# A change to a kernel

A Trainium2 kernel in Tile for eight cores. Each change is traced through the code before it is run; then its result is given, and at the end why.

## The inputs

From the reference program:

~~~python
D_MODEL = 1024
BATCH = 1
SEQ = 1024
DEPTH = 2
GRID_W = 64
CTX_LEN = 256
N_MIXERS = 2
EPS = 1e-6
RET_HEADS = 4
RET_DK = 256
RET_DV = 512
RET_QK = RET_HEADS * RET_DK
RET_V = RET_HEADS * RET_DV
RET_IN = 2 * RET_QK + 2 * RET_V
RET_CHUNK = 128
ROPE_BASE = 10000.0
LRU_WIDTH = 1280
LRU_BLOCKS = 10
LRU_BW = LRU_WIDTH // LRU_BLOCKS
CONV_W = 4
LRU_C = 8.0
N_RET = (DEPTH + 1) // 2
N_LRU = DEPTH // 2
kernel_name = "hybrid_retention_rglru_prefix_dit"
_drawn_inputs = setup_float32
def setup_float32(seed: int = 0) -> dict:
    key = jax.random.key(0)
    ks = jax.random.split(key, 24)
    f32 = jnp.float32
    nrm = lambda k, shape, s: jax.random.normal(k, shape, f32) * s
    x = nrm(ks[0], (BATCH, SEQ, D_MODEL), 1.0)
    c = nrm(ks[1], (BATCH, D_MODEL), 1.0)
    ctx = nrm(ks[2], (BATCH, CTX_LEN, D_MODEL), 1.0)
    c_ctx = nrm(ks[3], (D_MODEL,), 1.0)
    mod_w = nrm(ks[4], (DEPTH, D_MODEL, 3 * D_MODEL), D_MODEL ** -0.5)
    mod_b = nrm(ks[5], (DEPTH, 3 * D_MODEL), 0.02)
    norm_pre = 1.0 + nrm(ks[6], (DEPTH, D_MODEL), 0.02)
    norm_post = 1.0 + nrm(ks[7], (DEPTH, D_MODEL), 0.02)
    ret_w_in = nrm(ks[8], (N_RET, D_MODEL, RET_IN), D_MODEL ** -0.5)
    base = jnp.log1p(-(2.0 ** (-5.0 - jnp.arange(RET_HEADS, dtype=f32))))
    ret_log_decay = base * (1.0 + nrm(ks[9], (N_RET, 2, RET_HEADS), 0.1))
    ret_gn = 1.0 + nrm(ks[10], (N_RET, RET_V), 0.02)
    ret_w_out = nrm(ks[11], (N_RET, RET_V, D_MODEL), RET_V ** -0.5)
    lru_w_in = nrm(ks[12], (N_LRU, D_MODEL, 2 * LRU_WIDTH), D_MODEL ** -0.5)
    lru_conv_w = nrm(ks[13], (N_LRU, CONV_W, LRU_WIDTH), CONV_W ** -0.5)
    lru_conv_b = nrm(ks[14], (N_LRU, LRU_WIDTH), 0.01)
    lru_w_a = nrm(ks[15], (N_LRU, 2, LRU_BLOCKS, LRU_BW, LRU_BW), LRU_BW ** -0.5)
    lru_b_a = nrm(ks[16], (N_LRU, 2, LRU_WIDTH), 0.01)
    lru_w_x = nrm(ks[17], (N_LRU, 2, LRU_BLOCKS, LRU_BW, LRU_BW), LRU_BW ** -0.5)
    lru_b_x = nrm(ks[18], (N_LRU, 2, LRU_WIDTH), 0.01)
    a_pow_c = jax.random.uniform(ks[19], (N_LRU, 2, LRU_WIDTH), f32, 0.9, 0.999)
    a_base = a_pow_c ** (1.0 / LRU_C)
    lru_lambda = jnp.log(a_base) - jnp.log1p(-a_base)
    lru_w_out = nrm(ks[20], (N_LRU, LRU_WIDTH, D_MODEL), LRU_WIDTH ** -0.5)
    return {"x": x, "c": c, "ctx": ctx, "c_ctx": c_ctx,
            "mod_w": mod_w, "mod_b": mod_b, "norm_pre": norm_pre, "norm_post": norm_post,
            "ret_w_in": ret_w_in, "ret_log_decay": ret_log_decay, "ret_gn": ret_gn, "ret_w_out": ret_w_out,
            "lru_w_in": lru_w_in, "lru_conv_w": lru_conv_w, "lru_conv_b": lru_conv_b,
            "lru_w_a": lru_w_a, "lru_b_a": lru_b_a, "lru_w_x": lru_w_x, "lru_b_x": lru_b_x,
            "lru_lambda": lru_lambda, "lru_w_out": lru_w_out}
def setup_float32(seed=0):
    import zlib
    import numpy as np
    out = dict(_drawn_inputs(seed))
    spreads = {}
    factors = {'norm_pre': 2.705,
     'norm_post': 4.145,
     'ret_gn': 15.896,
     'lru_conv_b': 5.751,
     'lru_b_a': 64.0,
     'lru_b_x': 46.96}
    for name, (base, spread) in spreads.items():
        noise = np.random.default_rng([zlib.crc32(name.encode()), seed]).standard_normal(out[name].shape)
        drawn = base * np.exp(spread * noise) if base else spread * noise
        out[name] = __import__('jax').numpy.asarray(drawn.astype(out[name].dtype))
    for name, factor in factors.items():
        out[name] = (out[name] * factor).astype(out[name].dtype)
    return out
def setup_inputs():
    return {k: jnp.asarray(v).astype(jnp.bfloat16) for k, v in setup_float32(0).items()}
~~~

## The kernel

This version passes the check below. Parts that the changes do not touch are left out, as marked.

~~~python
import math
import numpy as np
import ml_dtypes
from concourse import mybir, bass
from concourse.libnrt import (TRN2_NUM_CORES_PER_NODE as NODE, PhysicalAddress,
                              get_dma_mask_from_physical, logical_to_physical_core_id)
from concourse.kernels.custom_comms.operand import DstId, remote_transfer
BF = mybir.dt.bfloat16
F32 = mybir.dt.float32
ALU = mybir.AluOpType
AF = mybir.ActivationFunctionType
C8 = ("core_a", "core_b", "hbm")
G8 = [list(range(8))]
EPS = 1e-6
SHARE = {
    "io": "KVp", "ic": "KVp", "HSX": "CM", "w_0": "KVp", "raw": "mu0", "t1": "mu1", "t2": "w_1", "hA1": "x1",
    "HBs": "xn", "x1t": "xnc", "x2": "junk", "gd": "QT",
    "HS": "SP", "xcv0": "SP",
    "GS": "dm", "aa0": "dm",
    "ON": "dn", "aa2": "dn",
# ... lines 21 to 27 stand in the diff
}
def input_shard_spec():
    return {
        "x": (None, C8, None),
        "ctx": (None, C8, None),
        "mod_w": (None, None, C8),
        "mod_b": (None, C8),
    }
# ... lines 36 to 41 stand in the diff
    ang = np.concatenate([(tok // 64)[:, None] * inv, (tok % 64)[:, None] * inv], -1)
    t = np.zeros((8, 128, 1024 + 128 + 8), np.float64)
    p = np.arange(128)
    for c in range(8):
        qh, q4 = c % 2, c % 4
        a = ang.reshape(8, 2, 64, 128)[:, qh].reshape(512, 128).T
# ... lines 48 to 57 left out
def _perm_table():
    pe = np.zeros((128, 2, 2, 128), np.float32)
    for f in range(2):
        for r in range(8):
            for a_ in range(16):
                pe[32 * (r % 4) + 16 * f + a_, f, r // 4, 16 * r + a_] = 1.0
    return pe.astype(ml_dtypes.bfloat16)
def kernel(tc, ins, outs):
    nc = tc.nc
    V, S, T, P = nc.vector, nc.scalar, nc.tensor, nc.gpsimd
    out = outs[0]
    import contextlib
    es = contextlib.ExitStack()
    with es:
        sbp = es.enter_context(tc.tile_pool(name="sb", bufs=1))
        class SB:
            def tile(self, shape, dt, name):
                return sbp.tile(shape, dt, name=name, tag=SHARE.get(name, name))
# ... lines 76 to 93 stand in the diff
        S.dma_start(out=vec0[16:22, :], in_=ins["mod_b"][:, :].rearrange("l (u p) -> (l u) p", p=128))
        xl = sb.tile([128, 1024], BF, name="xl")
# ... lines 96 to 105 stand in the diff
        ldb = sb.tile([128, 2], F32, name="ldb")
        P.dma_start(out=ldb[:].unsqueeze(2),
                    in_=ins["ret_log_decay"][0][:, bass.ds(head, 1)].partition_broadcast(128))
        ident = sb.tile([128, 128], BF, name="ident")
        P.memset(ident[:], 0.0)
        P.affine_select(out=ident[:], in_=ident[:], compare_op=ALU.not_equal, fill=1.0, base=0,
# ... lines 112 to 117 stand in the diff
        V.memset(qtr[:], 0.25)
        S.activation(out=wk.tile([128, 1], F32, name="warm")[:], in_=epsb[:], func=AF.Tanh)
        win = ins["ret_w_in"][0].rearrange("(k p) n -> p k n", p=128)
        wlin = ins["lru_w_in"][0].rearrange("(k p) n -> p k n", p=128)
        wo0 = ins["ret_w_out"][0].rearrange("(k p) n -> p k n", p=128)
        wo1 = ins["lru_w_out"][0]
        def gate(v):
            tc.keep_in_program_order(P.memset(v, 0.0))
        def wchunk(srcs, name, gated=False):
            t = wp.tile([128, 4096], BF, name=name, tag="w")
# ... lines 128 to 130 left out
            for src in srcs:
                n = src.shape[1] * src.shape[2]
                nc.sync.dma_start(out=t[:, o:o + n].rearrange("p (a b) -> p a b", a=src.shape[1]), in_=src)
                o += n
            return t
        def bcast(pairs, pat, kind="rearrange", after=None):
            dsts = [d for d, _ in pairs]
            with tc.collective(replica_groups=G8, shared_outs=dsts, sems=1) as cc:
                (r,) = cc.sems
                inc = 0
                for d, s_ in pairs:
                    inc += cc.remote_dma_broadcast_einops(d, s_, remote_sem=r, **{kind: pat})
# ... lines 143 to 154 stand in the diff
        actb = sb.tile([128, 8, 2], BF, name="actb")
        V.tensor_scalar(out=actb[:].rearrange("p k v -> p v k"), in0=act0[:], scalar1=0.5, scalar2=None, op0=ALU.mult)
        def mods(l, mw):
            ps = psB([128, 3, 2])
            for u in range(3):
                for k in range(8):
                    T.matmul(out=ps[:, u, :], lhsT=mw[:, k, 128 * u:128 * u + 128], rhs=actb[:, k, :],
                             start=(k == 0), stop=(k == 7))
            m = sb.tile([128, 3, 2], F32, name=f"mod{l}")
            V.tensor_tensor(out=m[:], in0=ps[:], in1=v0[:, 16 + 3 * l:19 + 3 * l].unsqueeze(2).broadcast_to([128, 3, 2]),
                            op=ALU.add)
            M = sb.tile([128, 24, 2], F32, name=f"MOD{l}")
            return M, m
        def mods_send(l, M, m, after=None):
            bcast([(M[:].rearrange("p (r u) v -> p r (u v)", r=8), m[:].rearrange("p u v -> p (u v)"))],
                  "R p f -> S p R f", "repeat", after)
        def mods_fin(l, M):
            a = sb.tile([128, 8, 2], F32, name=f"A{l}")
            V.scalar_tensor_tensor(out=a[:], in0=M[:, 8:16, :], scalar=1.0,
                                   in1=vv[:, 8 * l:8 * l + 8].unsqueeze(2).broadcast_to([128, 8, 2]),
                                   op0=ALU.add, op1=ALU.mult)
            A.append(a)
        A = []
        W = {}
        def ld_v():
            W["kq"] = wchunk([win[:, :, bass.ds(1024 + head * 256, 256)], win[:, :, bass.ds(head * 256, 256)]], "wkq", True)
            W["v"] = wchunk([win[:, :, bass.ds(2048 + head * 512, 512)]], "wv", True)
        M0, m0 = mods(0, mw0)
        mods_send(0, M0, m0, ld_v)
        bst = wk.tile([32, 2, 6], F32, name="bst")
        bag = wk.tile([32, 2], F32, name="bag")
# ... lines 186 to 206 stand in the diff
        V.tensor_scalar(out=xnc[:], in0=xc[:], scalar1=rr[0:32, 1:2], scalar2=None, op0=ALU.mult)
        xT = sb.tile([128, 8, 2, 80], BF, name="xT")
        HS = sb.tile([128, 4, 2, 8, 64], BF, name="HS")
        HSX = sb.tile([128, 4, 2, 8, 16], BF, name="HSX")
        HL = sb.tile([128, 8, 8, 64], BF, name="HL")
        HX = sb.tile([128, 8, 8, 16], BF, name="HX")
        def ld_rest():
            mw1 = sb.tile([128, 8, 384], BF, name="modw1")
            gate(mw1[0:1, 0, 0:1])
            nc.sync.dma_start(out=mw1[:], in_=ins["mod_w"][1].rearrange("(k p) n -> p k n", p=128))
            W["m1"] = mw1
            W["g"] = wchunk([win[:, :, bass.ds(4096 + head * 512, 512)]], "wg", True)
            W["o"] = [wchunk([wo0[:, 4 * i:4 * i + 4, :]], f"wo{i}", True) for i in range(2)]
        def wl(i):
            W.setdefault("l", []).append(wchunk([wlin[:, :, 512 * i:512 * i + 512]], f"wl{i}", True))
        def ld_o():
# ... lines 223 to 229 stand in the diff
                T.transpose(out=ps[:, j, 0:128], in_=xn[:, 128 * k:128 * k + 128], identity=ident[:])
                T.transpose(out=ps[:, j, 128:160], in_=xnc[:, 128 * k:128 * k + 128], identity=ident[0:32, 0:32])
            for j in range(4):
                k = 4 * g + j
                V.tensor_scalar(out=HS[:, 0, :, k, :], in0=ps[:, j, 0:128].rearrange("p (q a) -> p q a", q=2),
                                scalar1=A[0][:, k, 0:1], scalar2=M0[:, k, 0:1], op0=ALU.mult, op1=ALU.add)
                S.activation(out=HSX[:, 0, :, k, :], in_=ps[:, j, 128:160].rearrange("p (q a) -> p q a", q=2),
                             func=AF.Identity, scale=A[0][:, k, 1:2], bias=M0[:, k, 1:2])
# ... lines 238 to 246 stand in the diff
        V.tensor_scalar(out=lg[:], in0=ldb[:], scalar1=-1.0, scalar2=None, op0=ALU.mult)
        V.tensor_tensor(out=lg[:], in0=lg[:], in1=ldb[:], op=ALU.min)
        nlg = sb.tile([128, 2], F32, name="nlg")
        V.tensor_scalar(out=nlg[:], in0=lg[:], scalar1=-1.0, scalar2=None, op0=ALU.mult)
        TM = sb.tile([128, 2, 1024], BF, name="TM")
        io = sb.tile([128, 1024], F32, name="io")
        P.iota(io[:, 0:896].rearrange("p (t r a) -> p t r a", t=4, r=14), pattern=[[16, 4], [128, 14], [1, 16]], base=-768,
               channel_multiplier=0, allow_small_or_imprecise_dtypes=True)
        P.iota(io[:, 896:1024].rearrange("p (r a) -> p r a", r=8), pattern=[[32, 8], [1, 16]], base=0,
               channel_multiplier=0, allow_small_or_imprecise_dtypes=True)
        dm = sb.tile([128, 1280], F32, name="dm")
        dp = sb.tile([128, 1280], F32, name="dp")
        dn = sb.tile([128, 1280], F32, name="dn")
        def mask_o(o):
            for (a_, b_, sc) in ((0, 896, offs[:, o:o + 1]), (896, 1024, offs[:, 2 + o:3 + o])):
                V.tensor_scalar(out=dp[:, a_:b_], in0=io[:, a_:b_], scalar1=sc, scalar2=0.0, op0=ALU.add, op1=ALU.max)
                V.tensor_scalar(out=dn[:, a_:b_], in0=io[:, a_:b_], scalar1=sc, scalar2=0.0, op0=ALU.add, op1=ALU.min)
                V.tensor_scalar(out=dm[:, a_:b_], in0=io[:, a_:b_], scalar1=sc, scalar2=0.0, op0=ALU.add, op1=ALU.is_equal)
            S.activation(out=dp[:, 0:1024], in_=dp[:, 0:1024], func=AF.Exp, scale=lg[:, 0:1])
            S.activation(out=dn[:, 0:1024], in_=dn[:, 0:1024], func=AF.Exp, scale=nlg[:, 1:2])
# ... lines 267 to 279 stand in the diff
        wgb = sb.tile([128, 2, 2, 32], BF, name="wgb")
        for j, nm in enumerate(["lru_w_a", "lru_w_x"]):
            w = ins[nm][0]
            P.dma_start(out=wga[:, j].unsqueeze(2), in_=w[:, bass.ds(pid, 1)].rearrange("d o i j -> i d o j"))
            P.dma_start(out=wgb[:, j].unsqueeze(2),
                        in_=w[:, bass.ds(blkB, 1), :, bass.ds(q4 * 32, 32)].rearrange("d o i j -> i d o j"))
        KVo = sb.tile([128, 3840], BF, name="KVo")
        KVp = sb.tile([128, 3840], BF, name="KVp")
# ... lines 288 to 290 left out
        cosb = tab[:, 0:512].unsqueeze(1).broadcast_to([128, 2, 512])
        sinb = tab[:, 512:1024].unsqueeze(1).broadcast_to([128, 2, 512])
        def qk(wofs, dst, scale):
# ... lines 294 to 300 left out
            for eo in range(2):
                for k in range(8):
                    T.matmul(out=pc[:, eo, :], lhsT=Wt[:, k, eo:256:2], rhs=HX[:, k].rearrange("p r a -> p (r a)"),
                             start=(k == 0), stop=(k == 7))
            raw = sb.tile([128, 2, 512], BF, name="raw")
            for eo in range(2):
                S.activation(out=raw[:, eo, :], in_=pl[eo][:], func=AF.Copy, scale=scale)
            S.activation(out=dst[:, :, 512:640], in_=pc[:], func=AF.Copy, scale=scale)
            t1 = sb.tile([128, 2, 512], BF, name="t1")
            t2 = sb.tile([128, 2, 512], BF, name="t2")
            V.tensor_tensor(out=t1[:], in0=raw[:], in1=cosb, op=ALU.mult)
            V.tensor_tensor(out=t2[:], in0=raw[:], in1=sinb, op=ALU.mult)
# ... lines 313 to 336 stand in the diff
        with tc.collective(replica_groups=G8, shared_outs=[KVp[:]], sems=2) as cc:
            passed = cc.remote_sem_update_broadcast(cc.sems[1]).ins
            for arm in tc.SwitchCoreId([mybir.EngineType.Pool], n=NODE if same else 4 * NODE):
                me = arm.pa.phys
                pd = peers[0 if same else (arm.node_id_4 & 1)][me]
                pa_ = PhysicalAddress.from_phys(pd)
                mask = get_dma_mask_from_physical(me, pd)
                n_eng = bin(mask).count("1")
                cc.remote_dma_fused([remote_transfer(dst_ids=[DstId(rid=pa_.rid, pnc=pa_.pnc)], dma_engine_mask=mask,
                                                     remote_sem=cc.sems[0].sem, src=KVo[:], dst=KVp[:])])
# ... lines 347 to 394 stand in the diff
        GR = sb.tile([128, 8, 4, 80], BF, name="GR")
        pgc = psA([128, 4, 128])
        def silu_gate(ps, n, gdst, sc=None):
            th = wk.tile([128, 512], BF, name="th")
            S.activation(out=th[:, 0:n], in_=ps, func=AF.Tanh, scale=0.5)
            if sc is None:
                V.scalar_tensor_tensor(out=gdst, in0=th[:, 0:n], scalar=1.0, in1=ps, op0=ALU.add, op1=ALU.mult)
            else:
                gq = wk.tile([128, 512], BF, name="gq")
                V.scalar_tensor_tensor(out=gq[:, 0:n], in0=th[:, 0:n], scalar=1.0, in1=ps, op0=ALU.add, op1=ALU.mult)
                V.tensor_scalar(out=gdst, in0=gq[:, 0:n].rearrange("p (r a) -> p r a", r=8), scalar1=sc, scalar2=None, op0=ALU.mult)
# ... lines 406 to 451 left out
        ON = sb.tile([128, 5, 512], BF, name="ON")
        OR = sb.tile([128, 5, 512], BF, name="OR")
# ... lines 454 to 456 left out
        def ret_out(pos, t):
            po = psA([128, 512])
            if t < 4:
                for J in range(10):
                    T.matmul(out=po[:], lhsT=SP[:, J, 128 * t:128 * t + 128], rhs=vview((KVo, KVp)[J // 5])[:, J % 5, :],
                             start=(J == 0), stop=(J == 9))
            else:
                for o in range(2):
                    T.matmul(out=po[:], lhsT=SC[:, o, :], rhs=vview((KVo, KVp)[o])[:, 4, :], start=(o == 0), stop=(o == 1))
            st6 = wk.tile([128, 6], F32, name="st6")
            mv = wk.tile([128, 2], F32, name="mv")
            V.bn_stats(out=st6[:], in_=po[:])
            V.bn_aggr(out=mv[:], in_=st6[:])
            rs = wk.tile([128, 1], F32, name="rs")
            S.activation(out=rs[:], in_=mv[:, 1:2], func=AF.Sqrt, bias=epsb[:])
            V.reciprocal(out=rs[:], in_=rs[:])
            nb = wk.tile([128, 1], F32, name="nb")
            V.tensor_scalar(out=nb[:], in0=mv[:, 0:1], scalar1=rs[:], scalar2=-1.0, op0=ALU.mult, op1=ALU.mult)
            S.activation(out=ON[:, pos, :], in_=po[:], func=AF.Identity, scale=rs[:], bias=nb[:])
        PIECES = ((0, 2, slice(0, 5, 4)), (2, 4, slice(1, 3, 1)), (4, 5, slice(3, 4, 1)))
        order = (0, 4, 1, 2, 3)
# ... lines 478 to 487 stand in the diff
            ps = psB([128, 4, n, 128], BF)
            for e in range(4):
                for pos in range(p0, p1):
                    T.transpose(out=ps[:, e, pos - p0, :], in_=OR[:, pos, 128 * e:128 * e + 128], identity=ident[:])
# ... lines 492 to 505 stand in the diff
            for j in range(4):
                k = 4 * g + j
                T.transpose(out=ps[:, j, 0:128], in_=xl[:, 128 * k:128 * k + 128], identity=ident[:])
                T.transpose(out=ps[:, j, 128:160], in_=xc[:, 128 * k:128 * k + 128], identity=ident[0:32, 0:32])
# ... lines 510 to 524 stand in the diff
        for mp in range(4):
            ps = psA([128, 2, 2, 80])
            for mm in range(2):
                m = 2 * mp + mm
                n = 0
                for e in range(4):
                    for h in range(4):
                        Wt = W["o"][h][:].rearrange("p (k n) -> p k n", k=4)
                        T.matmul(out=ps[:, mm], lhsT=Wt[:, e, 128 * m:128 * m + 128], rhs=gated[:, e, 2 * h:2 * h + 2, :],
# ... lines 534 to 536 left out
            V.tensor_tensor(out=yG[:, 2 * mp:2 * mp + 2, :], in0=ps[:].rearrange("p m q a -> p m (q a)"),
                            in1=GF[:, 2 * mp:2 * mp + 2].rearrange("p m q a -> p m (q a)"), op=ALU.mult)
        def ss_bcast(sq):
            ps = psB([128, 160])
            for m in range(8):
                T.matmul(out=ps[:], lhsT=ones[:], rhs=sq[:, m, :], start=(m == 0), stop=(m == 7))
            r1 = wk.tile([128, 160], F32, name="r1")
            S.activation(out=r1[:], in_=ps[:], func=AF.Sqrt, scale=1.0 / 1024, bias=epsb[:])
            r2 = wk.tile([128, 160], F32, name="r2")
            V.reciprocal(out=r2[:], in_=r1[:])
            r2b = wk.tile([128, 160], BF, name="r2b")
# ... lines 548 to 553 stand in the diff
            sl = slice(4 * kk, 4 * kk + 4)
            V.tensor_tensor(out=yG[:, sl], in0=yG[:, sl], in1=rb[:].unsqueeze(1).broadcast_to([128, 4, 160]), op=ALU.mult)
# ... lines 556 to 561 stand in the diff
        for k in range(8):
            if k % 4 == 0:
                V.tensor_tensor(out=xr1[:, k:k + 4], in0=x1[:, k:k + 4], in1=rb[:].unsqueeze(1).broadcast_to([128, 4, 160]), op=ALU.mult)
            V.tensor_scalar(out=h1[:, k, :, 0:64], in0=xr1v[:, k, :, 0:64], scalar1=A[1][:, k, 0:1],
                            scalar2=M1[:, k, 0:1], op0=ALU.mult, op1=ALU.add)
            S.activation(out=h1[:, k, :, 64:80], in_=xr1v[:, k, :, 64:80], func=AF.Identity, scale=A[1][:, k, 1:2],
                         bias=M1[:, k, 1:2])
# ... lines 569 to 613 left out
        def conv(b):
            xc_ = sb.tile([128, 1536], BF, name=f"xcv{b}")
            bias = sAB[:, b, 4:5]
            for c in (2, 0, 1):
                n = 512 if c < 2 else 256
                ps = psA([128, 512])
                src = xpl[b][:, 512 * c:512 * c + 515] if c < 2 else xpc[b][:, 0:259]
# ... lines 621 to 639 left out
        def gates(u):
# ... lines 641 to 643 left out
            for ax in range(2):
                dst = ta[u] if ax == 0 else tx[u]
                bias = hb[:, u, ax:ax + 1]
# ... lines 647 to 696 left out
        V.tensor_tensor_scan(out=hB[0:64], data0=aa[2][0:64], data1=w_[2][0:64], initial=0.0, op0=ALU.mult, op1=ALU.add)
        pc = psB([128, 1])
        T.matmul(out=pc[64:128, :], lhsT=ident[0:64, 0:64], rhs=hB[0:64, 639:640], start=True, stop=True,
                 tile_position=(0, 64))
# ... lines 701 to 703 left out
        V.tensor_copy(out=ini[64:128], in_=pc[64:128, :])
        V.tensor_tensor_scan(out=hB[64:128], data0=aa[2][64:128], data1=w_[2][64:128], initial=ini[64:128], op0=ALU.mult, op1=ALU.add)
        gates(1)
        decay(1)
        V.tensor_tensor_scan(out=hA[0][:], data0=aa[0][:], data1=w_[0][:], initial=0.0, op0=ALU.mult, op1=ALU.add)
# ... lines 709 to 712 left out
        ph = [psB([128, 512]) for _ in range(2)]
# ... lines 714 to 725 left out
        ps = psB([128, 2, 128])
# ... lines 727 to 729 left out
        S.copy(out=gsp[:], in_=ps[:])
        x1t = sb.tile([128, 1024], BF, name="x1t")
        ps = psB([128, 1024], BF)
# ... lines 733 to 736 left out
        S.copy(out=x1t[:], in_=ps[:])
        Gb = sb.tile([128, 8], BF, name="Gb")
        V.tensor_copy(out=Gb[:], in_=Gt[:, 1, :, 0])
        G1 = sb.tile([128, 1024], F32, name="G1")
        for g in range(2):
            ps = psB([128, 512])
            for j in range(4):
                k = 4 * g + j
                T.matmul(out=ps[:, 128 * j:128 * j + 128], lhsT=Gb[:, k:k + 1].broadcast_to([128, 128]), rhs=ident[:],
                         start=True, stop=True)
            S.copy(out=G1[:, 512 * g:512 * g + 512], in_=ps[:])
        fin(1)
        V.tensor_tensor_scan(out=hA[1][:, ::-1], data0=aa[1][:, ::-1], data1=w_[1][:, ::-1], initial=0.0,
                             op0=ALU.mult, op1=ALU.add)
        HA = sb.tile([128, 1024], BF, name="HA")
# ... lines 752 to 757 stand in the diff
        V.scalar_tensor_tensor(out=gd[:, 0:8, :].rearrange("p a b -> p (a b)"), in0=OA[:].rearrange("p a b -> p (a b)"),
                               scalar=0.5, in1=gs1[:, 0:8, :].rearrange("p a b -> p (a b)"), op0=ALU.mult, op1=ALU.mult)
        sq2 = sb.tile([128, 2], F32, name="sq2")
        ys = []
        for nh in range(2):
            ps = psA([128, 512])
            order = [8, 9] + list(range(8))
            for n, kt in enumerate(order):
                if kt < 8:
                    rhs = W1[kt // 4][:].rearrange("p (k n) -> p k n", k=4)[:, kt % 4, 512 * nh:512 * nh + 512]
                else:
                    rhs = W1[2][:, 1024 * (kt - 8) + 512 * nh:1024 * (kt - 8) + 512 * nh + 512]
                T.matmul(out=ps[:], lhsT=gd[:, kt, :], rhs=rhs, start=(n == 0), stop=(n == 9))
            S.activation(out=junk[:, 512 * nh:512 * nh + 512], in_=ps[:], func=AF.Square, accum_out=sq2[:, nh:nh + 1])
            ys.append(ps)
        r3 = sb.tile([128, 1], F32, name="r3")
        V.tensor_tensor(out=r3[:], in0=sq2[:, 0:1], in1=sq2[:, 1:2], op=ALU.add)
        S.activation(out=r3[:], in_=r3[:], func=AF.Sqrt, scale=1.0 / 1024, bias=epsb[:])
# ... lines 776 to 785 stand in the diff
~~~

## The check

Each version is built for the chip and then run in the instruction-level simulator with its race detector on. The run must end, and the outputs must be finite and agree with the reference within bounds. A version can fail by a data race, a semaphore race, a deadlock, NaN or inf, wrong values, a read of memory that it has not written, or a refusal by the build. The simulator fills memory that was never written with NaN and refuses most reads of bytes that still belong to an earlier tile. Tile gives a tile its slot at its first write; tiles of one tag take their slots in the order in which the code first writes them, while other ready work may be reordered; a deadlock over slots is found when the kernel is built.

## Change 1, to the kernel above

~~~diff
--- before.py
+++ after.py
@@ -21,7 +21,7 @@
     "OR": "dp", "aa1": "dp",
     "modw1": "modw0", "ta0": "modw0",
     "GR": "HL", "G1": "HL",
-    "GF": "KVo", "ta1": "KVo",
+    "GF": "modw0", "ta1": "KVo",
     "gated": "KVp", "x2f": "KVp",
     "tx0": "yG", "xr1": "yG", "tx1": "sqy", "sq1": "sqy", "ta2": "QT", "tx2": "CM", "xo": "HX", "hA0": "xT",
     "xcv1": "TM", "XA": "xn", "XB": "xnc", "HA": "xl", "OA": "xc",
@@ -36,6 +36,14 @@
 def _pair_peers(node4):
     ph = [logical_to_physical_core_id(g, node4, trn_type="TRN2") for g in range(NODE)]
     return {ph[g]: ph[g ^ 1] for g in range(NODE)}
+def _roots(node4):
+    ph = [logical_to_physical_core_id(g, node4, trn_type="TRN2") for g in range(NODE)]
+    d = {}
+    for g in range(NODE):
+        first = g - g % 8
+        total = sum(bin(get_dma_mask_from_physical(ph[q], ph[first])).count("1") for q in range(first, first + 8))
+        d[ph[g]] = (g % 8, ph[first], total)
+    return d
 def _core_tables():
     inv = (10000.0 ** (-np.arange(64, dtype=np.float64) / 64))
     tok = np.arange(1024)
@@ -76,18 +84,18 @@
         sb = SB()
         wk = es.enter_context(tc.tile_pool(name="wk", bufs=2))
         wp = es.enter_context(tc.tile_pool(name="wp", bufs=8))
-        pa = es.enter_context(tc.tile_pool(name="pa", bufs=5, space=bass.MemoryType.PSUM))
+        pa = es.enter_context(tc.tile_pool(name="pa", bufs=4, space=bass.MemoryType.PSUM))
         pb = es.enter_context(tc.tile_pool(name="pb", bufs=3, space=bass.MemoryType.PSUM))
         def psA(shape, dt=F32, name="psa"):
             return pa.tile(shape, dt, name=name, tag="a")
         def psB(shape, dt=F32, name="psb"):
             return pb.tile(shape, dt, name=name, tag="b")
+        pw = es.enter_context(tc.tile_pool(name="pw", bufs=1, space=bass.MemoryType.PSUM))
         pid = nc.partition_id()
         head = pid // 2
         ET = mybir.EngineType
         es.enter_context(tc.manual_schedule(engines={ET.PE, ET.Activation, ET.DVE, ET.SP}))
         mw0 = sb.tile([128, 8, 384], BF, name="modw0")
-        nc.sync.dma_start(out=mw0[:], in_=ins["mod_w"][0].rearrange("(k p) n -> p k n", p=128))
         vec0 = sb.tile([22, 128], BF, name="vec0")
         S.dma_start(out=vec0[0:8, :], in_=ins["c"][0].rearrange("(k p) -> k p", p=128))
         S.dma_start(out=vec0[8:16, :], in_=ins["c_ctx"][:].rearrange("(k p) -> k p", p=128))
@@ -96,10 +104,18 @@
         xc = sb.tile([32, 1024], BF, name="xc")
         nc.sync.dma_start(out=xl[:], in_=ins["x"][0])
         nc.sync.dma_start(out=xc[:], in_=ins["ctx"][0])
+        nc.sync.dma_start(out=mw0[:], in_=ins["mod_w"][0].rearrange("(k p) n -> p k n", p=128))
         vec = sb.tile([48, 128], BF, name="vec")
         S.dma_start(out=vec[0:16, :], in_=ins["norm_pre"][:, :].rearrange("l (k p) -> (l k) p", p=128))
         S.dma_start(out=vec[16:32, :], in_=ins["norm_post"][:, :].rearrange("l (k p) -> (l k) p", p=128))
         S.dma_start(out=vec[32:48, :], in_=ins["ret_gn"][0].rearrange("(k p) -> k p", p=128))
+        vecl = sb.tile([110, 128], BF, name="vecl")
+        S.dma_start(out=vecl[0:40, :], in_=ins["lru_conv_w"][0].rearrange("j (b p) -> (j b) p", p=128))
+        S.dma_start(out=vecl[40:50, :], in_=ins["lru_conv_b"][0].rearrange("(b p) -> b p", p=128))
+        for j, nm in enumerate(["lru_b_a", "lru_b_x", "lru_lambda"]):
+            S.dma_start(out=vecl[50 + 20 * j:70 + 20 * j, :], in_=ins[nm][0].rearrange("d (b p) -> (d b) p", p=128))
+        perm = sb.tile([128, 2, 2, 128], BF, name="perm")
+        S.dma_start(out=perm[:], in_=nc.inline_tensor(_perm_table(), name="perm_tab")[:])
         tab = sb.tile([128, 1160], BF, name="tab")
         rt = nc.inline_tensor(_core_tables(), name="core_tab")
         P.dma_start(out=tab[:].unsqueeze(1), in_=rt[bass.ds(pid, 1)].rearrange("o p c -> p o c"))
@@ -112,6 +128,12 @@
                         pattern=[[-1, 128]], channel_multiplier=1)
         ones = sb.tile([128, 128], BF, name="ones")
         V.memset(ones[:], 1.0)
+        zt = sb.tile([128, 512], BF, name="zt")
+        V.memset(zt[:], 0.0)
+        wps = pw.tile([128, 512], F32, name="wps")
+        def warm(n):
+            for _ in range(n):
+                T.matmul(out=wps[:], lhsT=ones[:], rhs=zt[:], start=True, stop=True)
         epsb = sb.tile([128, 1], F32, name="epsb")
         V.memset(epsb[:], EPS)
         qtr = sb.tile([128, 1], F32, name="qtr")
@@ -143,12 +165,16 @@
                 if after is not None:
                     after()
                 cc.wait_inc(r, inc, acquire=dsts)
+        ssq = sb.tile([128, 2], F32, name="ssq")
+        V.memset(ssq[:], 1.0)
         ps = psB([128, 22], BF)
         T.transpose(out=ps[:], in_=vec0[:], identity=ident[0:22, 0:22])
         v0 = sb.tile([128, 22], F32, name="v0")
         V.tensor_copy(out=v0[:], in_=ps[:])
         th0 = sb.tile([128, 16], F32, name="th0")
         S.activation(out=th0[:], in_=v0[:, 0:16], func=AF.Tanh, scale=0.5)
+        junk = sb.tile([128, 1024], BF, name="junk")
+        S.activation(out=junk[:], in_=xl[:], func=AF.Square, accum_out=ssq[:, 0:1])
         act0 = sb.tile([128, 2, 8], F32, name="act0")
         V.scalar_tensor_tensor(out=act0[:].rearrange("p v k -> p (v k)"), in0=th0[:], scalar=1.0, in1=v0[:, 0:16],
                                op0=ALU.add, op1=ALU.mult)
@@ -186,21 +212,17 @@
         for i in range(2):
             V.bn_stats(out=bst[:, i, :], in_=xc[:, 512 * i:512 * i + 512])
         V.bn_aggr(out=bag[:], in_=bst[:].rearrange("p a b -> p (a b)"))
-        ssq = sb.tile([128, 2], F32, name="ssq")
-        V.memset(ssq[:], 1.0)
         V.tensor_tensor(out=ssq[0:32, 1:2], in0=bag[:, 0:1], in1=bag[:, 0:1], op=ALU.mult)
         V.tensor_tensor(out=ssq[0:32, 1:2], in0=ssq[0:32, 1:2], in1=bag[:, 1:2], op=ALU.add)
         rr = sb.tile([128, 2], F32, name="rr")
+        S.activation(out=rr[:, 0:1], in_=ssq[:, 0:1], func=AF.Sqrt, scale=1.0 / 1024, bias=epsb[:])
+        V.reciprocal(out=rr[:, 0:1], in_=rr[:, 0:1])
         S.activation(out=rr[0:32, 1:2], in_=ssq[0:32, 1:2], func=AF.Sqrt, bias=epsb[0:32])
-        junk = sb.tile([128, 1024], BF, name="junk")
-        S.activation(out=junk[:], in_=xl[:], func=AF.Square, accum_out=ssq[:, 0:1])
-        S.activation(out=rr[:, 0:1], in_=ssq[:, 0:1], func=AF.Sqrt, scale=1.0 / 1024, bias=epsb[:])
         ps = psB([128, 48], BF)
         T.transpose(out=ps[:], in_=vec[:], identity=ident[0:48, 0:48])
         vv = sb.tile([128, 48], F32, name="vv")
         V.tensor_copy(out=vv[:], in_=ps[:])
         V.reciprocal(out=rr[0:32, 1:2], in_=rr[0:32, 1:2])
-        V.reciprocal(out=rr[:, 0:1], in_=rr[:, 0:1])
         xn = sb.tile([128, 1024], BF, name="xn")
         xnc = sb.tile([32, 1024], BF, name="xnc")
         V.tensor_scalar(out=xn[:], in0=xl[:], scalar1=rr[:, 0:1], scalar2=None, op0=ALU.mult)
@@ -223,7 +245,7 @@
             W["o"] += [wchunk([wo0[:, 4 * i:4 * i + 4, :]], f"wo{i}", True) for i in range(2, 4)]
             wl(0)
         mods_fin(0, M0)
-        for g in range(2):
+        def make_h(g):
             ps = psB([128, 4, 160], BF)
             for j in range(4):
                 k = 4 * g + j
@@ -238,9 +260,19 @@
             for h in range(1, 4):
                 V.tensor_copy(out=HS[:, h, :, 4 * g:4 * g + 4, :], in_=HS[:, 0, :, 4 * g:4 * g + 4, :])
                 P.tensor_copy(out=HSX[:, h, :, 4 * g:4 * g + 4, :], in_=HSX[:, 0, :, 4 * g:4 * g + 4, :])
-            srcs = [t[:].rearrange("p h q k a -> p (h q) k a")[:, :, 4 * g:4 * g + 4, :] for t in (HS, HSX)]
-            bcast([(HL[:, 4 * g:4 * g + 4], srcs[0]), (HX[:, 4 * g:4 * g + 4], srcs[1])],
-                  "R p S k a -> S p k R a", "rearrange", ld_rest if g == 1 else None)
+        make_h(0)
+        make_h(1)
+        warm(11)
+        with tc.collective(replica_groups=G8, shared_outs=[HL[:], HX[:]], sems=2) as cc:
+            inc = []
+            for g in range(2):
+                srcs = [t[:].rearrange("p h q k a -> p (h q) k a")[:, :, 4 * g:4 * g + 4, :] for t in (HS, HSX)]
+                inc.append(sum(cc.remote_dma_broadcast_einops(d[:, 4 * g:4 * g + 4], s_, remote_sem=cc.sems[g],
+                                                              rearrange="R p S k a -> S p k R a")
+                               for d, s_ in zip((HL, HX), srcs)))
+            ld_rest()
+            for g in range(2):
+                cc.wait_inc(cc.sems[g], inc[g], acquire=[HL[:, 4 * g:4 * g + 4], HX[:, 4 * g:4 * g + 4]])
         offs = sb.tile([128, 6], F32, name="offs")
         V.tensor_copy(out=offs[:], in_=tab[:, 1152:1158])
         lg = sb.tile([128, 2], F32, name="lg")
@@ -267,13 +299,7 @@
             V.tensor_tensor(out=dp[:, 0:1024], in0=dp[:, 0:1024], in1=dn[:, 0:1024], op=ALU.add)
             V.scalar_tensor_tensor(out=TM[:, o, :], in0=dp[:, 0:1024], scalar=-1.0, in1=dm[:, 0:1024], op0=ALU.add, op1=ALU.add)
         mask_o(0)
-        vecl = sb.tile([110, 128], BF, name="vecl")
-        S.dma_start(out=vecl[0:40, :], in_=ins["lru_conv_w"][0].rearrange("j (b p) -> (j b) p", p=128))
-        S.dma_start(out=vecl[40:50, :], in_=ins["lru_conv_b"][0].rearrange("(b p) -> b p", p=128))
-        for j, nm in enumerate(["lru_b_a", "lru_b_x", "lru_lambda"]):
-            S.dma_start(out=vecl[50 + 20 * j:70 + 20 * j, :], in_=ins[nm][0].rearrange("d (b p) -> (d b) p", p=128))
-        perm = sb.tile([128, 2, 2, 128], BF, name="perm")
-        S.dma_start(out=perm[:], in_=nc.inline_tensor(_perm_table(), name="perm_tab")[:])
+        mask_o(1)
         blkB = pid // 4 + 8
         q4 = pid % 4
         wga = sb.tile([128, 2, 2, 128], BF, name="wga")
@@ -313,24 +339,58 @@
             V.tensor_tensor(out=dst[:, 0, 0:512], in0=t1[:, 0, :], in1=t2[:, 1, :], op=ALU.subtract)
             V.tensor_tensor(out=dst[:, 1, 0:512], in0=t2[:, 0, :], in1=t1[:, 1, :], op=ALU.add)
         qk(0, kview(KVo), 1.0)
-        mask_o(1)
-        CM = sb.tile([128, 2, 512], BF, name="CM")
-        ic = sb.tile([128, 512], F32, name="ic")
-        P.iota(ic[:].rearrange("p (t r a) -> p t r a", t=4, r=8), pattern=[[16, 4], [128, 8], [1, 16]], base=256,
-               channel_multiplier=0, allow_small_or_imprecise_dtypes=True)
-        for o in range(2):
-            V.tensor_scalar(out=dp[:, 512 * o:512 * o + 512], in0=ic[:], scalar1=offs[:, 4 + o:5 + o], scalar2=None, op0=ALU.add)
-        V.tensor_scalar(out=dn[:, 0:1024], in0=dp[:, 0:1024], scalar1=-1.0, scalar2=1280.0, op0=ALU.mult, op1=ALU.add)
-        S.activation(out=dp[:, 0:1024], in_=dp[:, 0:1024], func=AF.Exp, scale=lg[:, 0:1])
-        S.activation(out=dn[:, 0:1024], in_=dn[:, 0:1024], func=AF.Exp, scale=lg[:, 1:2])
-        V.tensor_tensor(out=CM[:].rearrange("p t f -> p (t f)"), in0=dp[:, 0:1024], in1=dn[:, 0:1024], op=ALU.add)
+        L = {}
+        def lru_consts():
+            ps = psB([128, 110], BF)
+            T.transpose(out=ps[:], in_=vecl[:], identity=ident[0:110, 0:110])
+            vl = sb.tile([128, 11, 10], F32, name="vl")
+            V.tensor_copy(out=vl[:].rearrange("p r b -> p (r b)"), in_=ps[:])
+            sAB = sb.tile([128, 2, 11], F32, name="sAB")
+            V.tensor_copy(out=sAB[:, 0, :].unsqueeze(2), in_=vl[:, :, bass.ds(pid, 1)])
+            V.tensor_copy(out=sAB[:, 1, :].unsqueeze(2), in_=vl[:, :, bass.ds(blkB, 1)])
+            sBb = sb.tile([128, 6], BF, name="sBb")
+            V.tensor_copy(out=sBb[:], in_=sAB[:, 1, 5:11])
+            sel4 = tab[:, 1024:1152]
+            ps = psB([128, 6])
+            T.matmul(out=ps[:], lhsT=sel4, rhs=sBb[:], start=True, stop=True)
+            cst = sb.tile([128, 3, 3], F32, name="cst")
+            for d in range(2):
+                V.tensor_copy(out=cst[:, d, :], in_=sAB[:, 0, 5 + d:11:2])
+            for r4 in range(4):
+                V.tensor_copy(out=cst[32 * r4:32 * r4 + 32, 2, :], in_=ps[32 * r4:32 * r4 + 32, r4 % 2:6:2])
+            hb = sb.tile([128, 3, 2], F32, name="hb")
+            V.tensor_scalar(out=hb[:], in0=cst[:, :, 0:2], scalar1=0.5, scalar2=None, op0=ALU.mult)
+            lam = sb.tile([128, 3], F32, name="lam")
+            V.tensor_copy(out=lam[:], in_=cst[:, :, 2])
+            spa = sb.tile([128, 3], F32, name="spa")
+            spm = sb.tile([128, 3], F32, name="spm")
+            V.tensor_scalar(out=spm[:], in0=lam[:], scalar1=-1.0, scalar2=0.0, op0=ALU.mult, op1=ALU.max)
+            V.tensor_scalar(out=spa[:], in0=lam[:], scalar1=-1.0, scalar2=None, op0=ALU.mult)
+            V.tensor_tensor(out=spa[:], in0=spa[:], in1=lam[:], op=ALU.min)
+            S.activation(out=spa[:], in_=spa[:], func=AF.Exp)
+            S.activation(out=spa[:], in_=spa[:], func=AF.Ln, bias=1.0)
+            V.tensor_tensor(out=spa[:], in0=spa[:], in1=spm[:], op=ALU.add)
+            hcn = sb.tile([128, 3], F32, name="hcn")
+            V.tensor_scalar(out=hcn[:], in0=spa[:], scalar1=-4.0, scalar2=None, op0=ALU.mult)
+            dg = sb.tile([128, 2, 4, 128], BF, name="dg")
+            for b in range(2):
+                for j in range(4):
+                    V.tensor_scalar(out=dg[:, b, j, :], in0=ident[:], scalar1=sAB[:, b, j:j + 1], scalar2=None, op0=ALU.mult)
+            xpl = [sb.tile([128, 1028], BF, name=f"xpl{i}") for i in range(2)]
+            xpc = [sb.tile([128, 260], BF, name=f"xpc{i}") for i in range(2)]
+            for t, n in ((xpl[0], 1026), (xpl[1], 1026), (xpc[0], 258), (xpc[1], 258)):
+                V.memset(t[:, 0:2], 0.0)
+                V.memset(t[:, n:n + 2], 0.0)
+            L.update(sAB=sAB, sel4=sel4, hb=hb, hcn=hcn, dg=dg, xpl=xpl, xpc=xpc)
         for i in range(5):
             ps = psA([128, 512])
             for k in range(8):
                 lh = HL[:, k, 2 * i:2 * i + 2, :].rearrange("p r a -> p (r a)") if i < 4 else HX[:, k].rearrange("p r a -> p (r a)")
                 T.matmul(out=ps[:], lhsT=lh, rhs=W["v"][:, 512 * k:512 * k + 512], start=(k == 0), stop=(k == 7))
             S.copy(out=vview(KVo)[:, i, :], in_=ps[:])
-            if i == 2:
+            if i == 1:
+                lru_consts()
+            if i == 3:
                 M1, m1 = mods(1, W["m1"])
         peers = [_pair_peers(0), _pair_peers(1)]
         same = peers[0] == peers[1]
@@ -347,48 +407,27 @@
             cc.wait_inc(cc.sems[0], n_eng, acquire=[KVp[:]])
             cc.wait_inc(cc.sems[1], passed.remote_sem_inc(), acquire=[KVp[:]])
         mods_send(1, M1, m1, ld_o)
-        ps = psB([128, 110], BF)
-        T.transpose(out=ps[:], in_=vecl[:], identity=ident[0:110, 0:110])
-        vl = sb.tile([128, 11, 10], F32, name="vl")
-        V.tensor_copy(out=vl[:].rearrange("p r b -> p (r b)"), in_=ps[:])
-        sAB = sb.tile([128, 2, 11], F32, name="sAB")
-        V.tensor_copy(out=sAB[:, 0, :].unsqueeze(2), in_=vl[:, :, bass.ds(pid, 1)])
-        V.tensor_copy(out=sAB[:, 1, :].unsqueeze(2), in_=vl[:, :, bass.ds(blkB, 1)])
-        sBb = sb.tile([128, 6], BF, name="sBb")
-        V.tensor_copy(out=sBb[:], in_=sAB[:, 1, 5:11])
-        sel4 = tab[:, 1024:1152]
-        ps = psB([128, 6])
-        T.matmul(out=ps[:], lhsT=sel4, rhs=sBb[:], start=True, stop=True)
-        cst = sb.tile([128, 3, 3], F32, name="cst")
-        for d in range(2):
-            V.tensor_copy(out=cst[:, d, :], in_=sAB[:, 0, 5 + d:11:2])
-        for r4 in range(4):
-            V.tensor_copy(out=cst[32 * r4:32 * r4 + 32, 2, :], in_=ps[32 * r4:32 * r4 + 32, r4 % 2:6:2])
-        hb = sb.tile([128, 3, 2], F32, name="hb")
-        V.tensor_scalar(out=hb[:], in0=cst[:, :, 0:2], scalar1=0.5, scalar2=None, op0=ALU.mult)
-        lam = sb.tile([128, 3], F32, name="lam")
-        V.tensor_copy(out=lam[:], in_=cst[:, :, 2])
-        spa = sb.tile([128, 3], F32, name="spa")
-        spm = sb.tile([128, 3], F32, name="spm")
-        V.tensor_scalar(out=spm[:], in0=lam[:], scalar1=-1.0, scalar2=0.0, op0=ALU.mult, op1=ALU.max)
-        V.tensor_scalar(out=spa[:], in0=lam[:], scalar1=-1.0, scalar2=None, op0=ALU.mult)
-        V.tensor_tensor(out=spa[:], in0=spa[:], in1=lam[:], op=ALU.min)
-        S.activation(out=spa[:], in_=spa[:], func=AF.Exp)
-        S.activation(out=spa[:], in_=spa[:], func=AF.Ln, bias=1.0)
-        V.tensor_tensor(out=spa[:], in0=spa[:], in1=spm[:], op=ALU.add)
-        hcn = sb.tile([128, 3], F32, name="hcn")
-        V.tensor_scalar(out=hcn[:], in0=spa[:], scalar1=-4.0, scalar2=None, op0=ALU.mult)
-        dg = sb.tile([128, 2, 4, 128], BF, name="dg")
-        for b in range(2):
-            for j in range(4):
-                V.tensor_scalar(out=dg[:, b, j, :], in0=ident[:], scalar1=sAB[:, b, j:j + 1], scalar2=None, op0=ALU.mult)
-        xpl = [sb.tile([128, 1028], BF, name=f"xpl{i}") for i in range(2)]
-        xpc = [sb.tile([128, 260], BF, name=f"xpc{i}") for i in range(2)]
-        for t, n in ((xpl[0], 1026), (xpl[1], 1026), (xpc[0], 258), (xpc[1], 258)):
-            V.memset(t[:, 0:2], 0.0)
-            V.memset(t[:, n:n + 2], 0.0)
+        sAB, sel4, hb, hcn, dg, xpl, xpc = L["sAB"], L["sel4"], L["hb"], L["hcn"], L["dg"], L["xpl"], L["xpc"]
         mods_fin(1, M1)
         qk(2048, QT[:], 1.0 / 16)
+        CM = sb.tile([128, 2, 512], BF, name="CM")
+        ic = sb.tile([128, 512], F32, name="ic")
+        P.iota(ic[:].rearrange("p (t r a) -> p t r a", t=4, r=8), pattern=[[16, 4], [128, 8], [1, 16]], base=256,
+               channel_multiplier=0, allow_small_or_imprecise_dtypes=True)
+        for o in range(2):
+            V.tensor_scalar(out=dp[:, 512 * o:512 * o + 512], in0=ic[:], scalar1=offs[:, 4 + o:5 + o], scalar2=None, op0=ALU.add)
+        V.tensor_scalar(out=dn[:, 0:1024], in0=dp[:, 0:1024], scalar1=-1.0, scalar2=1280.0, op0=ALU.mult, op1=ALU.add)
+        S.activation(out=dp[:, 0:1024], in_=dp[:, 0:1024], func=AF.Exp, scale=lg[:, 0:1])
+        S.activation(out=dn[:, 0:1024], in_=dn[:, 0:1024], func=AF.Exp, scale=lg[:, 1:2])
+        V.tensor_tensor(out=CM[:].rearrange("p t f -> p (t f)"), in0=dp[:, 0:1024], in1=dn[:, 0:1024], op=ALU.add)
+        Gt = sb.tile([128, 2, 8, 2], F32, name="Gt")
+        for l, M in enumerate((M0, M1)):
+            V.tensor_tensor(out=Gt[:, l], in0=M[:, 16:24, :],
+                            in1=vv[:, 16 + 8 * l:24 + 8 * l].unsqueeze(2).broadcast_to([128, 8, 2]), op=ALU.mult)
+        GF = sb.tile([128, 8, 2, 80], F32, name="GF")
+        for q in range(2):
+            S.copy(out=GF[:, :, q, 0:64], in_=Gt[:, 0, :, 0:1].broadcast_to([128, 8, 64]))
+            S.copy(out=GF[:, :, q, 64:80], in_=Gt[:, 0, :, 1:2].broadcast_to([128, 8, 16]))
         hgn = sb.tile([128, 4], F32, name="hgn")
         V.tensor_scalar(out=hgn[:], in0=vv[:, bass.ds(32 + 4 * head, 4)], scalar1=0.5, scalar2=None, op0=ALU.mult)
         GS = sb.tile([128, 8, 4, 80], BF, name="GS")
@@ -478,10 +517,6 @@
         def ld_l2():
             wl(3)
             wl(4)
-        def send(i):
-            p0, p1, _ = PIECES[i]
-            bcast([(OR[:, p0:p1].rearrange("p t f -> p (t f)"), ON[:, p0:p1].rearrange("p t f -> p (t f)"))],
-                  "R (S a) f -> S (R a) f", "rearrange", ld_l2 if i == 2 else None)
         def combine(i):
             p0, p1, tsl = PIECES[i]
             n = p1 - p0
@@ -492,14 +527,16 @@
             for e in range(4):
                 V.tensor_tensor(out=gav[:, e, :, tsl, :], in0=ps[:, e].rearrange("p t (r a) -> p r t a", r=8),
                                 in1=GRv[:, :, e, tsl, :], op=ALU.mult)
-        ret_out(0, 0)
-        ret_out(1, 4)
-        send(0)
-        ret_out(2, 1)
-        ret_out(3, 2)
-        send(1)
-        ret_out(4, 3)
-        send(2)
+        with tc.collective(replica_groups=G8, shared_outs=[OR[:]], sems=3) as cc:
+            for i, (p0, p1, _) in enumerate(PIECES):
+                for pos in range(p0, p1):
+                    ret_out(pos, order[pos])
+                inc = cc.remote_dma_broadcast_einops(
+                    OR[:, p0:p1].rearrange("p t f -> p (t f)"), ON[:, p0:p1].rearrange("p t f -> p (t f)"),
+                    remote_sem=cc.sems[i], rearrange="R (S a) f -> S (R a) f")
+                if i == 2:
+                    ld_l2()
+                cc.wait_inc(cc.sems[i], inc, acquire=[OR[:, p0:p1]])
         combine(0)
         for g in range(2):
             ps = psB([128, 4, 160], BF)
@@ -510,15 +547,8 @@
             for q in range(2):
                 V.tensor_copy(out=xT[:, 4 * g:4 * g + 4, q, 0:64], in_=ps[:, :, 64 * q:64 * q + 64])
                 V.tensor_copy(out=xT[:, 4 * g:4 * g + 4, q, 64:80], in_=ps[:, :, 128 + 16 * q:144 + 16 * q])
-        Gt = sb.tile([128, 2, 8, 2], F32, name="Gt")
-        for l, M in enumerate((M0, M1)):
-            V.tensor_tensor(out=Gt[:, l], in0=M[:, 16:24, :],
-                            in1=vv[:, 16 + 8 * l:24 + 8 * l].unsqueeze(2).broadcast_to([128, 8, 2]), op=ALU.mult)
-        GF = sb.tile([128, 8, 2, 80], F32, name="GF")
-        for q in range(2):
-            P.tensor_copy(out=GF[:, :, q, 0:64], in_=Gt[:, 0, :, 0:1].broadcast_to([128, 8, 64]))
-            P.tensor_copy(out=GF[:, :, q, 64:80], in_=Gt[:, 0, :, 1:2].broadcast_to([128, 8, 16]))
         combine(1)
+        warm(5)
         combine(2)
         yG = sb.tile([128, 8, 160], BF, name="yG")
         sqy = sb.tile([128, 8, 160], BF, name="sqy")
@@ -548,6 +578,7 @@
             V.tensor_copy(out=r2b[:], in_=r2[:])
             return r2b
         rb = ss_bcast(sqy)
+        warm(9)
         x1 = sb.tile([128, 8, 160], BF, name="x1")
         sq1 = sb.tile([128, 8, 160], BF, name="sq1")
         for kk in range(2):
@@ -556,6 +587,7 @@
             V.tensor_tensor(out=x1[:, sl], in0=yG[:, sl], in1=xT[:, sl].rearrange("p k q a -> p k (q a)"), op=ALU.add)
             S.activation(out=sq1[:, sl], in_=x1[:, sl], func=AF.Square)
         rb = ss_bcast(sq1)
+        warm(8)
         xr1 = sb.tile([128, 8, 160], BF, name="xr1")
         h1 = sb.tile([128, 8, 2, 80], BF, name="h1")
         xr1v = xr1[:].rearrange("p k (q a) -> p k q a", q=2)
@@ -752,6 +784,10 @@
         V.tensor_tensor(out=HA[:], in0=hA[0][:, 256:1280], in1=hA[1][:, 0:1024], op=ALU.add)
         OA = sb.tile([128, 8, 128], BF, name="OA")
         bcast([(OA[:], HA[:].rearrange("p (s t) -> p s t", s=8))], A2A)
+        OUT = [wp.tile([128, 8, 512], BF, name=f"OUT{i}", tag="w") for i in range(2)]
+        for i in range(2):
+            P.memset(OUT[i][:], 0.0)
+        warm(10)
         gd = sb.tile([128, 10, 128], BF, name="gd")
         for f in range(2):
             V.scalar_tensor_tensor(out=gd[:, 8 + f, :], in0=OB[f][:], scalar=0.5, in1=gsp[:, f, :], op0=ALU.mult, op1=ALU.mult)
@@ -776,10 +812,26 @@
         V.reciprocal(out=r3[:], in_=r3[:])
         x2 = sb.tile([128, 1024], BF, name="x2")
         x2f = sb.tile([128, 1024], F32, name="x2f")
-        OUT = [wp.tile([128, 8, 512], BF, name=f"OUT{i}", tag="w") for i in range(2)]
         for nh in range(2):
             sl = slice(512 * nh, 512 * nh + 512)
             V.scalar_tensor_tensor(out=x2f[:, sl], in0=ys[nh][:], scalar=r3[:], in1=G1[:, sl], op0=ALU.mult, op1=ALU.mult)
             V.tensor_tensor(out=x2[:, sl], in0=x2f[:, sl], in1=x1t[:, sl], op=ALU.add)
-            bcast([(OUT[nh][:], x2[:, sl])], "R p f -> S p R f", "repeat")
-            nc.sync.dma_start(out=out[0].rearrange("(r p) d -> p r d", p=128)[:, :, sl], in_=OUT[nh][:])
+        roots = [_roots(0), _roots(1)]
+        same = roots[0] == roots[1]
+        with tc.collective(replica_groups=G8, shared_outs=[OUT[0][:], OUT[1][:]], sems=3) as cc:
+            passed = cc.remote_sem_update_broadcast(cc.sems[2]).ins
+            for arm in tc.SwitchCoreId([mybir.EngineType.Pool], n=NODE if same else 4 * NODE):
+                me = arm.pa.phys
+                rank, pd, total = roots[0 if same else (arm.node_id_4 & 1)][me]
+                pa_ = PhysicalAddress.from_phys(pd)
+                mask = get_dma_mask_from_physical(me, pd)
+                for nh in range(2):
+                    cc.remote_dma_fused([remote_transfer(dst_ids=[DstId(rid=pa_.rid, pnc=pa_.pnc)], dma_engine_mask=mask,
+                                                         remote_sem=cc.sems[nh].sem, src=x2[:, 512 * nh:512 * nh + 512],
+                                                         dst=OUT[nh][:, rank, :])])
+                if rank == 0:
+                    for nh in range(2):
+                        cc.wait_inc(cc.sems[nh], total, acquire=[OUT[nh][:]])
+            cc.wait_inc(cc.sems[2], passed.remote_sem_inc(), acquire=[x2[:]])
+        for nh in range(2):
+            nc.sync.dma_start(out=out[0].rearrange("(r p) d -> p r d", p=128)[:, :, 512 * nh:512 * nh + 512], in_=OUT[nh][:])
~~~

### Trace

1. Hunks in order.
 - SHARE: `GF` moves from tag `KVo` to tag `modw0`.
 - `_roots` is added: rank, first core and total engine count.
 - PSUM: pool `pa` goes from 5 to 4, new pool `pw` has 1.
 - The `mw0` load moves after `xl` and `xc`. The `vecl` and `perm` loads move up on the Activation queue.
 - `zt`, `wps` and `warm` are added.
 - `ssq`'s memset, `junk` and the Square move up. The Sqrt and reciprocal on column 0 move up.
 - The `make_h` broadcasts merge into one collective with two semaphores.
 - `mask_o(1)` moves before `qk(0, ...)`. The `CM`/`ic` block moves from before the V-projection loop to after `qk(2048, ...)`, hence after the `KVp` collective.
 - `lru_consts` is called at i == 1, and `mods(1)` at i == 3.
 - `Gt` and `GF` move before `hgn`; the GF copies go from Pool to ScalarE.
 - The three sends become one collective with three semaphores.
 - `warm` calls are added. `OUT` is created and zeroed earlier. The final broadcast becomes a gather to rank 0.

2. PSUM banks. `pa` 4 + `pb` 3 + `pw` 1 = 8 banks, and PSUM has 8 banks of 2 KiB. `wps` is 512 fp32 = 2048 B, one bank, and each `warm` matmul has 512 columns. The only printed writer of `wps` is TensorE, each with `start=True`, so no second engine meets it in that bank. In the output loop `ys` holds two `pa` slots of four. This closes.

3. `ssq`. `V.memset(ssq[:], 1.0)` now precedes `S.activation(out=junk[:], in_=xl[:], ..., accum_out=ssq[:, 0:1])`, which writes column 0. The later V writes touch rows 0:32 of column 1. `rr[:, 0:1]` is read by the `xn` multiply after the moved reciprocal. `epsb` is memset before the first Sqrt. Each read has an earlier writer.

4. `GF` in `modw0`. Tag order is `mw0` (8·384·2 = 6144 B), `modw1` (6144 B), `GF` (8·2·80·4 = 5120 B), then `ta0`. `modw1`'s readers are the matmuls of `mods(1, W["m1"])` at i == 3, ahead of the GF writes. Does `ta0` come before GF's last read? `gates` is defined after the `yG` multiply that reads GF, so `ta0` follows. The former tag `KVo` would now be live at that spot, since `ret_out` still reads `KVo`. GF's own move is consistent with its share.

5. `ic` asks the same question, because it moved and its share did not. The table still says `"io": "KVp", "ic": "KVp"`; every table line is printed, in the excerpt or the diff, and none reassigns `ic`. `KVp` itself falls to `SHARE.get(name, name)`, so tag `KVp`. The pool is `tc.tile_pool(name="sb", bufs=1)`, so this tag has one slot.
 - Before the change: `io` was written, read by `mask_o(0)` and `mask_o(1)`; then `ic` was written by `P.iota` and read by two `V.tensor_scalar`; only afterwards did the collective write `KVp`. Slot order: io, ic, KVp.
 - After the change: `mask_o(0)` and `mask_o(1)` finish with `io`. Then the collective with `shared_outs=[KVp[:]]` takes the slot. After it come `mods_send`, `qk(2048, ...)`, and only then `P.iota(ic[:]...)`. Slot order: io, KVp, ic.

6. Is `KVp` dead by the time `ic` is to be written? No. `ret_out`, called further down, has `rhs=vview((KVo, KVp)[J // 5])[:, J % 5, :]`. For J = 0..4 it reads `KVo`, for J = 5..9 `KVp`, at every t < 4; t = 4 reads `vview(KVp)[:, 4, :]` at o = 1. The calls are order 0, 4, 1, 2, 3, so `KVp`'s last access is the matmul at pos 4, t = 3, J = 9. The slot is released only after that matmul.

7. Can the matmul at pos 4 run without `ic`? DVE runs in its written order, being among the engines of `tc.manual_schedule(engines={ET.PE, ET.Activation, ET.DVE, ET.SP})`. Its order has `V.tensor_scalar(out=dp[:, 512 * o:512 * o + 512], in0=ic[:], ...)` ahead of `V.bn_stats(out=st6[:], in_=po[:])` in every `ret_out`.
 - Each `ret_out` takes a `psA` slot: pos 0..3 fill four at most, and pos 4 needs one back. Release of pos 0's slot needs `bn_stats` and the ScalarE write of `ON`, whose scale and bias come from DVE.
 - So the matmul at pos 4 waits on DVE's `bn_stats`; DVE waits on the `ic` read; the `ic` read waits on `P.iota`; `P.iota` waits on the slot, which waits on that matmul. The cycle is closed using printed lines alone.
 - A second cycle also exists through ScalarE: `S.activation(out=dp[:, 0:1024], ...)` for `CM` reads `dp` from the blocked DVE ops and precedes every later ScalarE operation, including all `ON` writes.

8. Can Pool write `ic` ahead of the collective and restore the old order? Pool is not under the manual schedule, so its ready work may be reordered. But tiles of one tag take their slot in the code's order of first writes, so `KVp` goes before `ic`. Reordering does not open the cycle. Nor is there a data overwrite: Tile holds the write back instead of letting it land on live `KVp` bytes.

9. Rest of that block. `CM` shares with `HSX`, whose last printed reads are the broadcast sources; `tx2` comes later. `offs` and `lg` are written long before. `dp` and `dn` precede `OR` and `ON`. These raise nothing.

10. `lru_consts`. It reads `vecl`, loaded earlier; `blkB`, set before `wga`; and `tab`. Results go through `L` and are unpacked under their old names before later use. `M1, m1` at i == 3 precede `mods_send(1, ...)`. This is in order.

11. Collectives. In the merged `HL`/`HX` one, semaphore g counts `inc[g]` from its own two broadcasts, so the two halves do not mix. In the `OR` one each piece has its own semaphore and `acquire` slice. In the final gather, ranks write separate `OUT[nh][:, rank, :]`, and rank 0 waits for `total` on `cc.sems[nh]`, the sum of all eight masks' counts. Other ranks hold the memset zeros. Whether the check reads their outputs is not printed, but no simulated run is reached to ask it.

12. Weighing. The space, PSUM and semaphore items close or stay secondary. The slot cycle on tag `KVp` holds on every schedule: `ic`, moved after `KVp`, needs a slot that `KVp` keeps until `ret_out`, and `ret_out` stands behind `ic`'s readers. The forecast is a deadlock over slots, expected to be reported while the kernel is built, before any value is computed.

Verdict before the run: it deadlocks (chance of passing: 3 in 100).

### Result

The version deadlocked.

~~~text
concourse.bass_interp.DeadlockException: Deadlock detected!
Tile ic_735 (needed by I-736, InstIota from kernel.py::415) is waiting for a slot of tag 'KVp' of pool 'sb' (bufs=1); all of that tag's slots are held by KVp_362.
Tile GR_754 (needed by I-902, InstRemoteDMABroadcastHostgenTriggerAnt from kernel.py::160) is waiting for a slot of tag 'HL' of pool 'sb' (bufs=1); all of that tag's slots are held by HL_240.
Tile psb_793 (needed by I-794, InstMatmult from kernel.py::462) is waiting for a slot of tag 'b' of pool 'pb' (bufs=3); all of that tag's slots are held by psb_758, psb_785, psb_789.
If the tiles on a line above must be live at the same time, raise bufs= for their tag or give some of them another tag.
Core 0, ins I-737, InstTensorScalarPtr from kernel.py::418 deadlocked waiting for instruction I-736, InstIota from kernel.py::415 to complete in instruction I-737
Core 0, ins I-738, InstTensorScalarPtr from kernel.py::418 deadlocked waiting for instruction I-736, InstIota from kernel.py::415 to complete in instruction I-738
Core 0, ins I-738, InstTensorScalarPtr from kernel.py::418 deadlocked waiting for instruction I-737, InstTensorScalarPtr from kernel.py::418 to start in instruction I-738
Core 0, ins I-739, InstTensorScalarPtr from kernel.py::419 deadlocked waiting for instruction I-737, InstTensorScalarPtr from kernel.py::418 to complete in instruction I-739
Core 0, ins I-739, InstTensorScalarPtr from kernel.py::419 deadlocked waiting for instruction I-738, InstTensorScalarPtr from kernel.py::418 to complete in instruction I-739
Core 0, ins I-740, InstActivation from kernel.py::420 deadlocked waiting for instruction I-739, InstTensorScalarPtr from kernel.py::419 to complete in instruction I-740
Core 0, ins I-740, InstActivation from kernel.py::420 deadlocked waiting for instruction I-737, InstTensorScalarPtr from kernel.py::418 to complete in instruction I-740
[cut]
~~~

## Trying a fix

Steps 5 to 7 found it: `ic_735`, needed by `P.iota` I-736, waits for tag `KVp`, held by `KVp_362`; I-737 to I-740 follow. A repair needs a slot free after `qk(2048, ...)`. Tag `mu0`, left by `raw`, gives one and keeps the block's new place.

~~~diff
--- before.py
+++ after.py
@@ -14,5 +14,5 @@
 EPS = 1e-6
 SHARE = {
-    "io": "KVp", "ic": "KVp", "HSX": "CM", "w_0": "KVp", "raw": "mu0", "t1": "mu1", "t2": "w_1", "hA1": "x1",
+    "io": "KVp", "ic": "mu0", "HSX": "CM", "w_0": "KVp", "raw": "mu0", "t1": "mu1", "t2": "w_1", "hA1": "x1",
     "HBs": "xn", "x1t": "xnc", "x2": "junk", "gd": "QT",
     "HS": "SP", "xcv0": "SP",
~~~

`raw` takes 2·512·2 = 2048 B and `ic` 512·4 = 2048 B, so the slot does not grow. The second `raw` is last read by the multiplies of `qk(2048, ...)`, before `ic`; the tile `mu0` likely comes far later, in left-out lines. The `HL` and `b` waits should go with the blocked ScalarE and DVE. Remaining risks are four `psA` slots in left-out code, and the new gather, whose other cores send out zeros. Chance of passing: 80 in 100.

The patched version passed the check.

The pass confirms that `ic` in tag `mu0` cures the fault, with every hunk of the change kept. Its first write now waits for the last use of the second `raw`, and the pass shows that whatever later tile takes tag `mu0` in the left-out lines, which the forecast could only call likely, got its slot. The other hunks passed only together, so none is proven alone, and the patched version was not run on a chip. A free slot after `qk(2048, ...)` is not the only possible repair: the block could also go back ahead of the collective that writes `KVp`, which was not run.

## Why change 1 failed

A tag with one slot serves its tiles in the order of their first writes, and the next tile waits for the last use of the one before it; the stated slot order gives this rule. Before the change the position of the `ic` block protected the shared tag: `ic` was written and read ahead of the collective that first writes `KVp`, so its slot was free again by then. After the change `KVp` takes the slot first and keeps it until the last matmul of `ret_out` that reads it, and that matmul stands behind the DVE and ScalarE work that waits for `ic`.

On a chip. The build stops while the instructions are being ordered, so no program exists and nothing reaches a chip.

The trace in hindsight. Steps 5 to 7 decided the case and hold: the slot order in step 5, the continued reads of `KVp` in step 6, and the closed cycle through DVE and ScalarE in step 7.

Step 7 drew the closing edge through `psA` at pos 4. The message also lists a matmul, I-794, waiting for a slot of tag `b`, so TensorE likely stopped before `ret_out`; the cycle stands either way.

The patched version differs from the failing one only in the `ic` entry. Its pass therefore also answers the doubt of step 11 about cores that keep a zeroed `OUT`: the check accepts it.

To carry over. When a block that first writes a tile is moved, list every tile of its tag in the new order of first writes, and check that the holder ahead of it can reach its last use without any instruction that waits for, or is queued behind, the moved tile's writers or readers.
